# A change to a kernel

A Trainium2 kernel in raw Bass. Each change is traced through the code before it is run; then its result is given, and at the end why.

## The inputs

From the reference program:

~~~python
D_MODEL = 1024
BATCH = 1
SEQ = 512
DEPTH = 2
DEC_BATCH = 8
DEC_SEQ = 1
PAST_LEN = 256
PAGE_SIZE = 128
N_A = DEPTH // 2
N_B = DEPTH - N_A
HEAD_DIM = 64
N_HEADS = D_MODEL // (2 * HEAD_DIM)
QK_DIM = N_HEADS * 2 * HEAD_DIM
V_DIM = N_HEADS * 2 * HEAD_DIM
D_FF = ((8 * D_MODEL // 3 + 255) // 256) * 256
CONV_WIDTH = 31
ROPE_THETA = 10000.0
Q_BLOCK = 128
EPS = 1e-6
LAMBDA_STD = 0.1
kernel_name = "yoco_conformer_diffattn_step"
_drawn_inputs = setup_inputs
def setup_inputs(seed: int = 0) -> dict:
    key = jax.random.key(seed)
    ks = jax.random.split(key, 32)
    n_pages = PAST_LEN // PAGE_SIZE
    n_pool = (DEC_BATCH * n_pages * 5) // 4
    f32 = jnp.float32
    nrm = lambda k, shape, s: jax.random.normal(k, shape, f32) * s
    gain = lambda k, shape: 1.0 + 0.02 * jax.random.normal(k, shape, f32)
    page_table = jax.random.permutation(ks[5], n_pool)[:DEC_BATCH * n_pages]
    page_table = page_table.reshape(DEC_BATCH, n_pages).astype(jnp.int32)
    return {
        "x_prompt": nrm(ks[0], (BATCH, SEQ, D_MODEL), 1.0),
        "x_sample": nrm(ks[1], (DEC_BATCH, DEC_SEQ, D_MODEL), 1.0),
        "state_conv": nrm(ks[2], (N_A, DEC_BATCH, CONV_WIDTH - 1, D_MODEL), 0.5),
        "cache_k": nrm(ks[3], (n_pool, PAGE_SIZE, N_HEADS, 2 * HEAD_DIM), 1.0),
        "cache_v": nrm(ks[4], (n_pool, PAGE_SIZE, N_HEADS, 2 * HEAD_DIM), 1.0),
        "page_table": page_table,
        "norm_ffn": gain(ks[6], (DEPTH, 2, D_MODEL)),
        "ffn_w_in": nrm(ks[7], (DEPTH, 2, D_MODEL, 2 * D_FF), D_MODEL ** -0.5),
        "ffn_w_out": nrm(ks[8], (DEPTH, 2, D_FF, D_MODEL), D_FF ** -0.5),
        "norm_mix": gain(ks[9], (DEPTH, D_MODEL)),
        "conv_w_in": nrm(ks[10], (N_A, D_MODEL, 2 * D_MODEL), D_MODEL ** -0.5),
        "conv_b_in": nrm(ks[11], (N_A, 2 * D_MODEL), 0.02),
        "conv_dw": nrm(ks[12], (N_A, CONV_WIDTH, D_MODEL), CONV_WIDTH ** -0.5),
        "conv_dw_b": nrm(ks[13], (N_A, D_MODEL), 0.02),
        "conv_ln_g": gain(ks[14], (N_A, D_MODEL)),
        "conv_ln_b": nrm(ks[15], (N_A, D_MODEL), 0.02),
        "conv_w_out": nrm(ks[16], (N_A, D_MODEL, D_MODEL), D_MODEL ** -0.5),
        "conv_b_out": nrm(ks[17], (N_A, D_MODEL), 0.02),
        "kv_norm": gain(ks[18], (D_MODEL,)),
        "w_kv": nrm(ks[19], (D_MODEL, QK_DIM + V_DIM), D_MODEL ** -0.5),
        "w_q": nrm(ks[20], (N_B, D_MODEL, QK_DIM), D_MODEL ** -0.5),
        "lambda_q1": nrm(ks[21], (N_B, HEAD_DIM), LAMBDA_STD),
        "lambda_k1": nrm(ks[22], (N_B, HEAD_DIM), LAMBDA_STD),
        "lambda_q2": nrm(ks[23], (N_B, HEAD_DIM), LAMBDA_STD),
        "lambda_k2": nrm(ks[24], (N_B, HEAD_DIM), LAMBDA_STD),
        "subln_g": gain(ks[25], (N_B, 2 * HEAD_DIM)),
        "w_o": nrm(ks[26], (N_B, V_DIM, D_MODEL), V_DIM ** -0.5),
        "norm_final": gain(ks[27], (D_MODEL,)),
    }
def setup_inputs(seed=0):
    import zlib
    import numpy as np
    out = dict(_drawn_inputs(seed))
    spreads = {}
    factors = {'norm_ffn': 3.76,
     'norm_mix': 2.667,
     'conv_b_in': 2.754,
     'conv_ln_g': 3.259,
     'conv_ln_b': 2.867,
     'kv_norm': 2.906,
     'lambda_q1': 4.077,
     'lambda_k1': 6.874,
     'subln_g': 41.346,
     'norm_final': 9.702,
     'conv_b_out': 5.392}
    for name, (base, spread) in spreads.items():
        noise = np.random.default_rng([zlib.crc32(name.encode()), seed]).standard_normal(out[name].shape)
        drawn = base * np.exp(spread * noise) if base else spread * noise
        out[name] = __import__('jax').numpy.asarray(drawn.astype(out[name].dtype))
    for name, factor in factors.items():
        out[name] = (out[name] * factor).astype(out[name].dtype)
    return out
~~~

## The kernel

This version passes the check below. Parts that the changes do not touch are left out, as marked.

~~~python
import math
from contextlib import ExitStack
import numpy as np
import concourse.bass as bass
from concourse import mybir
from concourse.alu_op_type import AluOpType as ALU
F32 = mybir.dt.float32
F32R = mybir.dt.float32r
BF16 = mybir.dt.bfloat16
I32 = mybir.dt.int32
ACT = mybir.ActivationFunctionType
AX = mybir.AxisListType
P = 128
D = 1024
KD = D // P
SEQ = 512
NS = 8
T = SEQ + NS
HALF = T // 2
FF = 2816
KF = FF // P
HEADS = 8
HD = 64
CW = 31
PAST = 256
PAGE = 128
NPG = PAST // PAGE
# ... lines 28 to 32 left out
MIX = KF - KD
NEG = -1.0e30
# ... lines 35 to 41 left out
C_ID, C_ROT, C_MASK, C_PAIR, C_EVEN, C_ODD = 0, P, 2 * P, 3 * P, 3 * P + HD, 3 * P + HD + 1
NCST = C_ODD + 1
# ... lines 44 to 46 left out
    def __init__(self, kind, tiles, chunks, per, weights, j=0):
        self.kind, self.tiles, self.chunks, self.per, self.weights, self.j = kind, tiles, chunks, per, weights, j
# ... lines 49 to 67 left out
    for ph in phases:
        ph.chunk0, ph.unit0, ph.pair0, ph.h0 = chunk, unit, pairs, h
# ... lines 70 to 73 left out
        if ph.kind in ("up", "conv_in", "k", "q"):
# ... lines 75 to 81 left out
def trunk(nc, xT, vec_d, cst_d, rope_d, lam_d, stateT, state, cache_k, cache_v, pages, w_in, w_out, c_in, c_out,
          w_kv, w_q, w_o, y_d, conv_d, new_state_d, k_d, v_d, vs_d):
    q_dram = nc.dram_tensor("q_dram", (NS, D), F32, kind="Internal").ap()
    phases = plan(w_in, w_out, c_in, c_out, w_kv, w_q, w_o)
    KIND = {}
    for ph in phases:
        KIND.setdefault(ph.kind, []).append(ph)
    last_phase = phases[-1]
    with ExitStack() as ctx:
        def sb(name, shape, dt=F32):
            return ctx.enter_context(nc.sbuf_tensor(name, shape, dt))
        def sem(name):
            return ctx.enter_context(nc.semaphore(name))
# ... lines 95 to 103 left out
        where = {}
# ... lines 105 to 115 left out
        t_gate = place("t_gate", [P, 2, T])
# ... lines 117 to 119 left out
        cst = place("cst", [P, NCST])
# ... lines 121 to 133 left out
        mx_s = place("mx_s", [P, 4])
# ... lines 135 to 143 left out
        XG, HH, HL = where["xg_hi"][0], where["h_hi"][0], where["h_lo"][0]
        room = MIX * T * 4
        def over(base, size, items):
            made, at = [], base
            for name, shape in items:
                made.append(place(name, shape, at=at))
                at = where[name][1]
            assert at <= base + size, (items, at - base - size)
            return made
        lam_row, lam_prod = over(HH, room, [("lam_row", [1, 4, HD]), ("lam_prod", [1, 2, HD])])
        conv, made_0 = over(HL, room, [("conv", [P, KD, T]), ("made_0", [P, ACT_TAPS - 1, SEQ])])
        glu, conv_b, tail, diag, made_1 = over(HH, room, [
            ("glu", [P, 2, CW - 1 + T]), ("conv_b", [P, SEQ]), ("tail", [P, KD, CW - 1 + NS]), ("diag", [P, 2, PE_TAPS, P]),
            ("made_1", [P, ACT_TAPS, SEQ])])
        STATE_TILES = 4
        past, = over(HH + (KF - STATE_TILES) * T * 4, STATE_TILES * T * 4, [("past", [P, KD, CW - 1, NS])])
        weighed, = over(where["sq"][0], 2 * T * 4, [("weighed", [P, CW - 1, NS])])
# ... lines 161 to 180 stand in the diff
        unit = [ps_all[:, 2 * s:2 * s + 2, 0:HALF] for s in range(2)]
        ps_stat = ps_all[:, 4:6, 0:HALF]
        ps_rot = ps_all[:, 6:8, 0:HALF]
# ... lines 184 to 189 left out
        drained = sem("drained")
# ... lines 191 to 214 left out
        rope_done = sem("rope_done")
# ... lines 216 to 229 left out
        in_kt, in_vt = sem("in_kt"), sem("in_vt")
        vec_in = sem("vec_in")
        x_in = [sem(f"x_in{i}") for i in range(4)]
# ... lines 233 to 238 stand in the diff
        max_done = sem("max_done")
        exp_done = sem("exp_done")
        a_done = sem("a_done")
# ... lines 242 to 246 left out
        o_lo_made = sem("o_lo_made")
        kprod_done = sem("kprod_done")
        kred_done = sem("kred_done")
        d_new, d_scores, d_max, d_exp, d_weights = (sem(n) for n in ("d_new", "d_scores", "d_max", "d_exp", "d_weights"))
        d_turned, d_turned_read, d_out, d_squared, d_stat, d_normed = (
            sem(n) for n in ("d_turned", "d_turned_read", "d_out", "d_squared", "d_stat", "d_normed"))
# ... lines 253 to 271 left out
        def groups(engine, ph, body, first=False, last=False):
# ... lines 273 to 308 left out
        LN_DIRECT = 5
        ln_sq = [t_out[:, 0, :], t_out[:, 1, :], t_act[:, 1, :]]
        Q0 = KIND["q"][0].unit0
# ... lines 312 to 321 stand in the diff
            return diag[:, (m + i // PE_TAPS) % 2 if isinstance(m, int) else m, i % PE_TAPS, :]
        def v_slot(i):
            n = BATCH * NPG
            if i < n:
                return len(K_SLOTS) + i % len(V_FIRST), (i - len(V_FIRST) if i >= len(V_FIRST) else None)
            slot = i - n
            if slot < len(K_SLOTS):
                return slot, None
            first = slot - len(K_SLOTS)
            return slot, first + len(V_FIRST) if first + len(V_FIRST) < n else first
# ... lines 332 to 336 left out
        def _(sp):
            def load_chunk(ph, g, c):
                n = ph.chunk0 + 4 * g + c
                if not (isinstance(n, int) and n < 4):
                    wait_then_address(sp, weights_ready, n - 3)
                dst = raw[:, c, 0:ph.tiles * P].rearrange("p (k c) -> p k c", c=P)
                sp.dma_start(dst, ph.weights(g, c)).then_inc(raw_full[c], 16)
# ... lines 344 to 346 left out
            def load_page(i):
                if i >= len(K_SLOTS):
                    sp.wait_ge(kprod_done, i - len(K_SLOTS) + 1)
                s = i % len(K_SLOTS)
                sp.dma_start(K_SLOTS[s], page_of(i, cache_k)).then_inc(k_page_full[s], 16)
            def load_q(b):
                if b >= 2:
                    sp.wait_ge(kprod_done, NPG * (b - 1))
                sp.dma_start(qb[:, b % 2, :], q_dram[b:b + 1, :].broadcast_to([P, D])).then_inc(qb_full[b % 2], 16)
            def load_v_page(i):
                slot, before = v_slot(i)
                if slot < len(K_SLOTS) and before is None:
                    sp.wait_ge(kprod_done, NS * NPG)
                if before is not None:
                    sp.wait_ge(v_page_used, before + 1)
                sp.dma_start(V_ALL[slot], page_of(i, cache_v)).then_inc(v_page_full[i], 16)
            first_chunk = phases[0]
            sp.dma_start(vec[:, :], vec_d).then_inc(vec_in, 16)
            for i in range(len(x_in)):
                k = slice(i * KD // len(x_in), (i + 1) * KD // len(x_in))
                if i < 2:
                    half = slice(i * KD // 2, (i + 1) * KD // 2)
                    dst = raw[:, 0, i * KD // 2 * P:(i + 1) * KD // 2 * P].rearrange("p (k c) -> p k c", c=P)
                    sp.dma_start(dst, first_chunk.weights(0, 0)[:, half, :]).then_inc(raw_full[0] if i else first_half, 16)
                sp.dma_start(x[:, k, :], xT[:, k, :]).then_inc(x_in[i], 16)
            load_chunk(first_chunk, 0, 1)
            sp.dma_start(cst[:, :], cst_d).then_inc(inputs, 16)
            sp.dma_start(lam_row[0:1, :, :], lam_d).then_inc(inputs, 16)
            sp.dma_start(pages_s[0:1, :], pages).then_inc(inputs, 16)
            load_chunk(first_chunk, 0, 2)
            load_chunk(first_chunk, 0, 3)
            sp.dma_start(past[:, :, :, :], stateT).then_inc(in_state, 16)
            for ph in phases:
                if ph.kind == "o":
                    for c in range(4):
                        load_chunk(ph, 0, c)
# ... lines 383 to 394 stand in the diff
                        load_v_page(i)
                    for c in range(4):
                        load_chunk(ph, 1, c)
                elif ph.kind == "conv_in":
# ... lines 399 to 401 left out
                else:
                    groups(sp, ph, lambda g: [load_chunk(ph, g, c) for c in range(4)
                                              if not (ph is first_chunk and isinstance(g, int))], first=ph is first_chunk)
            sp.wait_ge(kv_out, N_KV_OUT)
            sp.wait_ge(out_done, N_OUT)
        @block.tensor
        def _(pe):
            def chunk(ph, g, c, between=(), tiles=None, halves=(0, 1)):
# ... lines 410 to 419 left out
                if part == 0 and not (isinstance(u, int) and u < 2):
                    pe.wait_ge(drained, u - 1)
                opening = isinstance(g, int) and g == 0 and (c < ph.per or ph.kind == "conv_out" and c == 1) and ph.kind != "v"
                last_v = ph.kind == "v" and g == ph.groups - 1 and c == 3
                for k in tiles:
# ... lines 425 to 439 left out
                    for i, (w, m) in enumerate(((w_hi, hi), (w_hi, lo), (w_lo, hi))):
                        for s in halves:
                            mm = nc.tensor.matmul(unit[slot][:, s, :], w[:, c % 2, k * P:(k + 1) * P],
# ... lines 443 to 448 left out
            def mean(m, src, out):
                for s in range(2):
                    mm = nc.tensor.matmul(out[:, s, :], ones_d[:, :], src[:, s * HALF:(s + 1) * HALF],
                                          start=m == 0, stop=m == KD - 1)
                return mm
            def tap_products(m):
# ... lines 455 to 458 left out
                for i in range(n):
                    if i % PE_TAPS == 0:
                        pe.wait_ge(diag_made, PE_TAPS * m + min(i + PE_TAPS, n))
                    mm = nc.tensor.matmul(ps_all[:, 4 + m % 2, :], diagonal(m, i), glu[:, m % 2, v + i:v + i + SEQ],
# ... lines 463 to 469 left out
            def layer_norm(made):
                tap_products(KD - 1)
                for m in range(KD - 3, KD):
                    mm = conv_mean(m)
# ... lines 474 to 480 left out
            def variance(sums, free):
# ... lines 482 to 486 left out
                for s in range(2):
                    mm = nc.tensor.matmul(ps_stat[:, s, :], ones_d[:, :], acc[:, s * HALF:(s + 1) * HALF], start=True, stop=True)
# ... lines 489 to 495 left out
            def turn_v(m):
# ... lines 497 to 501 left out
                for t in range(SEQ // P):
                    mm = nc.tensor.transpose(ps_all[:, 6, t * P:(t + 1) * P], t_gate[:, m % 2, t * P:(t + 1) * P],
                                             cst[:, C_ID:C_ID + P])
                mm.then_inc(v_turned, 1)
            def scores(s):
# ... lines 507 to 514 left out
                for c in range(2):
                    rows = slice(c * HD, (c + 1) * HD)
                    nc.tensor.matmul(ps_all[:, 2 * (s % 2) + c, 0:keys], qT[rows, h, t * P:(t + 1) * P],
                                     kT[rows, h, 0:keys], start=True, stop=False)
                for c in range(2):
                    mm = nc.tensor.matmul(ps_all[:, 2 * (s % 2) + c, keys - P:keys], ident_b[:, :], mask_b[:, :],
                                          start=False, stop=True)
                mm.then_inc(scores_done, 1)
            def turn_a(s):
# ... lines 524 to 526 left out
                for k in range(s % (SEQ // P) + 1):
                    mm = nc.tensor.transpose(ps_all[:, 4, k * P:(k + 1) * P],
                                             at_n[:, s % 2, k * P:(k + 1) * P], cst[:, C_ID:C_ID + P])
                mm.then_inc(aT_done, 1)
            def values(s):
# ... lines 532 to 535 left out
                for k in range(t + 1):
                    mm = nc.tensor.matmul(ps_all[:, 6, t * P:(t + 1) * P], aT[:, s % 2, k * P:(k + 1) * P],
                                          vT[:, h, k * P:(k + 1) * P], start=k == 0, stop=k == t)
                mm.then_inc(o_done, 1)
            def turn_o(h):
                pe.wait_ge(o_normed, h + 1)
                if h:
                    pe.wait_ge(o_lo_made, h)
                for t in range(SEQ // P):
# ... lines 545 to 571 stand in the diff
                pe.wait_ge(d_turned_read, b // BATCH + 1)
                pe.wait_ge(v_page_full[i], 16)
                for c in range(2):
                    mm = nc.tensor.matmul(ps_all[c * HD:(c + 1) * HD, 5, :], at_dec[g][:, b * HD:(b + 1) * HD],
                                          V_ALL[v_slot(i)[0]][:, c * SEQ:(c + 1) * SEQ],
                                          start=i == 0, stop=i == NS * NPG - 1)
                mm.then_inc(v_page_used, 1)
            def attention():
# ... lines 580 to 586 stand in the diff
                        scores(s + 2)
                    if s < STEPS:
# ... lines 589 to 611 stand in the diff
                pe.wait_ge(d_av_copied, 1)
                for h in range(HEADS):
                    at_f, c = h % 4 * P, h // 4
                    rows = slice(c * HD, (c + 1) * HD)
                    mm = nc.tensor.matmul(ps_all[:, 4 + c, h % 4 * NS:(h % 4 + 1) * NS], av[rows, at_f:at_f + P],
                                          cst[rows, C_ID + c * HD + h:C_ID + (c + 1) * HD:HEADS], start=True, stop=True)
                mm.then_inc(d_av_turned, 1)
                turn_o(HEADS - 1)
# ... lines 620 to 631 left out
            for ph in phases:
                if fresh(ph):
                    sums += KD
                def ramp():
                    half = KD // 2
# ... lines 637 to 683 left out
        def _(act):
# ... lines 685 to 691 left out
            def ahead(ph, g, c):
                to = coming(ph, g, c)
                if to:
                    round_hi(*to)
# ... lines 696 to 708 left out
            half = KD // 2 * P
# ... lines 710 to 774 left out
            def conv_in(ph):
# ... lines 776 to 821 left out
                for m in range(KD):
                    act.wait_ge(ln_scaled, m + 1)
                    nc.scalar.activation(t_act[:, m % 2, :], t_gate[:, m % 2, :], ACT.Silu, scale=col("ln_g", m),
                                         bias=col("ln_b", m)).then_inc(ln_done, 1)
# ... lines 826 to 832 left out
            def rotary(ph):
                r0, u0 = (0, K0) if ph.kind == "k" else (KD, Q0)
# ... lines 835 to 872 left out
            def attention():
                def exps(s):
# ... lines 875 to 878 left out
                    for c in range(2):
                        e = nc.scalar.activation(pr[:, s % 2, c, 0:keys], ps_all[:, 2 * (s % 2) + c, 0:keys], ACT.Exp,
                                                 bias=nmx[:, s % 2, c:c + 1],
                                                 accum_out=lsum[:, s // 4 % 2, s % 4, c:c + 1])
                    e.then_inc(exp_done, 1)
# ... lines 884 to 903 stand in the diff
                    if s < STEPS:
                        keys = (s % 4 + 1) * P
                        act.wait_ge(aT_done, s + 1)
                        nc.scalar.activation(aT[:, s % 2, 0:keys], ps_all[:, 4, 0:keys], ACT.Copy
                                             ).then_inc(aT_copied, 1)
                    if s - 1 in SCORES_AT:
# ... lines 910 to 916 stand in the diff
                        act.wait_ge(o_done, s)
                        o_t = ps_all[:, 6, t * P:(t + 1) * P]
                        nc.scalar.activation(junk[:, :], o_t, ACT.Square, accum_out=ssq[:, h % 2, t:t + 1])
                        nc.scalar.activation(o_raw[h % 2][:, t, :], o_t, ACT.Copy).then_inc(o_taken, 1)
                act.wait_ge(d_out, 1)
                nc.scalar.activation(dec_sq[:, :], dec_o[:, :], ACT.Square).then_inc(d_squared, 1)
                head_hi(HEADS - 1)
                act.wait_ge(d_normed, 1)
                nc.scalar.activation(h_hi[:, MIX:KF, SEQ:T], dec_n[:, :].rearrange("p (h b) -> p h b", h=HEADS),
                                     ACT.Copy, scale=sub_g[:, 0:1]).then_inc(o_hi_made, 1)
# ... lines 927 to 946 left out
        def _(dve):
            links = [0]
            def link(instruction):
                links[0] += 1
                instruction.then_inc(dve_self, 1)
                dve.wait_ge(dve_self, links[0])
# ... lines 953 to 959 left out
            def ahead(ph, g, c):
                to = coming(ph, g, c)
                if to:
                    split_lo(*to)
# ... lines 964 to 986 left out
            half = KD // 2 * P
# ... lines 988 to 1099 left out
            def conv_in(ph):
# ... lines 1101 to 1142 left out
                for i in range(1, KD - LN_DIRECT):
# ... lines 1144 to 1146 left out
                    nc.vector.tensor_tensor(acc[:, :], acc[:, :] if i > 1 else ln_sq[0], ln_sq[i], ALU.add).then_inc(ln_summed, 1)
# ... lines 1148 to 1152 left out
                for m in range(KD):
                    nc.vector.tensor_tensor(t_gate[:, m % 2, :], conv[:, m, :], rstd[:, :], ALU.mult).then_inc(ln_scaled, 1)
# ... lines 1155 to 1157 left out
            def rotary(ph):
                r0 = 0 if ph.kind == "k" else KD
                cs = cs_k if ph.kind == "k" else cs_q
                def sine(r):
                    dve.wait_ge(swapped[r % 2], 64 * (r // 2 + 1))
                    nc.vector.tensor_tensor(t_out[:, r % 2, :], t_out[:, r % 2, :], cs[:, 1, :], ALU.mult).then_inc(sin_done, 1)
# ... lines 1164 to 1169 stand in the diff
                        if ph.kind == "q":
                            nc.vector.scalar_tensor_tensor(halves(t_gate[:, r % 2, :]), unit[c % 2], SCALE, halves(rstd[:, :]),
# ... lines 1172 to 1179 stand in the diff
                            sine(r - 1)
                if ph.kind == "k":
                    sine(r0 + KD - 1)
                else:
                    attention(ph, sine)
            def v(ph):
                for g in range(ph.groups):
                    for c in range(4):
# ... lines 1188 to 1192 left out
                        if m < 2:
                            dve.wait_ge(rope_done, KD - 1 + m)
# ... lines 1195 to 1197 left out
                        scaled(t_gate[:, m % 2, :], m % 2).then_inc(drained, 1)
# ... lines 1199 to 1203 left out
            def attention(ph, sine):
                def maxima(s):
                    keys = (s % 4 + 1) * P
                    dve.wait_ge(scores_done, s + 1)
                    nc.vector.tensor_reduce(nmx[:, s % 2, :], ps_all[:, 2 * (s % 2):2 * (s % 2) + 2, 0:keys], AX.X, ALU.max,
                                            negate=True).then_inc(max_done, 1)
                def combine(s):
                    e, keys = s % 2, (s % 4 + 1) * P
                    dve.wait_ge(exp_done, s + 1)
                    both = lsum[:, s // 4 % 2, s % 4, :]
# ... lines 1214 to 1217 left out
                    nc.vector.scalar_tensor_tensor(at_n[:, e, 0:keys], pr[:, e, 1, 0:keys], coef[:, e:e + 1], pr[:, e, 0, 0:keys],
                                                   ALU.mult, ALU.add).then_inc(a_done, 1)
                def own_scores():
                    dve.wait_ge(rope_done, 2 * KD)
                    nc.vector.memset(z_dec[:, :, :, :], 0.0).then_inc(d_new, 1)
                    dve.wait_ge(d_new, 1)
                    for c in range(2):
                        rows = slice(c * HD, (c + 1) * HD)
                        nc.vector.scalar_tensor_tensor(z_dec[rows, :, :, c].rearrange("p b h -> p h b"), qT[rows, :, SEQ:T], float(D),
                                                       kT[rows, :, SEQ:T], ALU.mult, ALU.mult).then_inc(d_new, 1)
# ... lines 1228 to 1234 stand in the diff
                    link(nc.vector.reciprocal(mx_s[rows, 3:4], mx_s[rows, 2:3]))
                    link(nc.vector.tensor_tensor(mx_s[rows, 0:1], mx_s[rows, 3:4], pairco[rows, :], ALU.mult))
                    nc.vector.tensor_scalar(p_dec[rows, :], p_dec[rows, :], mx_s[rows, 0:1], None, ALU.mult).then_inc(d_weights, 1)
                def take_weights(n):
                    mine = slice(n * BATCH, (n + 1) * BATCH)
                    dve.wait_ge(d_turned, n + 1)
                    dve.wait_ge(d_cleared, 2)
                    half, step = HD // 2, HD + HEADS
                    for g in range(NPG):
# ... lines 1244 to 1251 stand in the diff
                def multiply(i):
                    b, g = divmod(i, NPG)
# ... lines 1254 to 1259 stand in the diff
                    b, g = divmod(i, NPG)
                    dve.wait_ge(kprod_done, i + 1)
                    nc.vector.tensor_reduce(s_dec[:, g, b, :], kprod[:, :].rearrange("p (j d) -> p j d", d=HD), AX.X,
                                            ALU.add).then_inc(kred_done, 1)
                def head_var(h):
                    l0 = lsum[:, h % 2, :, 0]
                    link(nc.vector.scalar_tensor_tensor(var[:, 0:SEQ // P], l0, EPS, l0, ALU.mult, ALU.mult))
                    dve.wait_ge(o_taken, SEQ // P * (h + 1))
                    nc.vector.scalar_tensor_tensor(var[:, 0:SEQ // P], ssq[:, h % 2, :], 1.0 / P, var[:, 0:SEQ // P],
                                                   ALU.mult, ALU.add).then_inc(o_var, 1)
                def head_lo(h):
                    dve.wait_ge(o_hi_made, h + 1)
# ... lines 1272 to 1279 stand in the diff
                    if s - 1 in SCORES_AT:
                        sample_maxima(SCORES_AT.index(s - 1))
                    if s in TURN_AT:
                        sample_weights(TURN_AT.index(s))
                    if 0 <= i < NS * NPG:
                        multiply(i)
                    if s + 2 < STEPS:
                        maxima(s + 2)
                    if 0 <= i < NS * NPG:
                        reduce(i)
                    h, t = divmod(s - 5, 4)
                    if t == 0 and h >= 0:
                        head_var(h)
# ... lines 1293 to 1299 stand in the diff
                    if s in TURN_AT:
                        take_weights(TURN_AT.index(s))
                dve.wait_ge(v_page_used, NS * NPG)
                nc.vector.tensor_copy(av[:, :], ps_all[:, 5, :]).then_inc(d_av_copied, 1)
                head_var(HEADS - 1)
                head_lo(HEADS - 2)
                dve.wait_ge(d_av_turned, 1)
                dve.wait_ge(d_turned_read, 2)
                nc.vector.tensor_tensor(halves(dec_o[:, :]), ps_all[:, 4:6, 0:HD // 2], halves(own[:, :]), ALU.add).then_inc(d_out, 1)
                head_lo(HEADS - 1)
                dve.wait_ge(d_stat, 1)
                nc.vector.tensor_scalar(var[0:HD, 0:1], ps_all[0:HD, 4, 0:1], D / P, EPS, ALU.mult, ALU.add).then_inc(d_inv, 1)
                dve.wait_ge(d_spread, 1)
                nc.vector.tensor_tensor(dec_n[:, :], ps_all[:, 4, 0:HD], dec_o[:, :], ALU.mult).then_inc(d_normed, 1)
                dve.wait_ge(o_hi_made, HEADS + 1)
                nc.vector.scalar_tensor_tensor(h_lo[:, MIX:KF, SEQ:T], dec_n[:, :].rearrange("p (h b) -> p h b", h=HEADS),
                                               sub_g[:, 0:1], h_hi[:, MIX:KF, SEQ:T], ALU.mult, ALU.subtract).then_inc(o_lo_made, 1)
# ... lines 1317 to 1336 left out
        def _(pool):
# ... lines 1338 to 1366 left out
            def add_products():
# ... lines 1368 to 1371 left out
                for m in range(KD):
# ... lines 1373 to 1380 left out
                    pool.dma_start(p[0], p[2], accum_op=ALU.add).then_inc(four_added, 16)
# ... lines 1382 to 1385 left out
                    pool.dma_start(p[4], p[6], accum_op=ALU.add).then_inc(three_added, 16)
                    pool.wait_ge(four_added, 16 * (m + 1))
                    pool.wait_ge(three_added, 16 * (m + 1))
                    pool.dma_start(p[0], p[4], accum_op=ALU.add).then_inc(seven_added, 16)
            def load_for(ph):
# ... lines 1391 to 1394 left out
                elif ph.kind == "q":
                    pool.dma_start(cs_q[:, :, :], rope_d).then_inc(in_rope[1], 16)
                    pool.wait_ge(kv_out, N_KV_OUT)
                    pool.dma_start(kT[:, :, :], k_d).then_inc(in_kt, 16)
            def rotary(ph):
                r0, u0 = (0, K0) if ph.kind == "k" else (KD, Q0)
                cs, out = (cs_k, k_new) if ph.kind == "k" else (cs_q, qT)
                def both(r):
                    pool.wait_ge(sin_done, r + 1)
                    pool.wait_ge(cos_done, r + 1)
                    nc.gpsimd.tensor_tensor(out[:, r - r0, :], t_act[:, r % 2, :], t_out[:, r % 2, :], ALU.add
# ... lines 1406 to 1414 stand in the diff
                        pool.dma_start(vT[:, :, t * P:(t + 1) * P], v_d[t * P:(t + 1) * P, :].rearrange("p (h f) -> p h f", f=P)
                                       ).then_inc(in_vt, 16)
                both(r0 + KD - 1)
            def attention():
                pool.wait_ge(chunk_used, KIND["o"][0].chunk0)
                for g in range(NPG):
                    nc.gpsimd.memset(at_dec[g][:, :], 0.0).then_inc(d_cleared, 1)
                def head_power(h):
# ... lines 1423 to 1425 left out
                    nc.gpsimd.tensor_tensor(o_raw[h % 2], o_raw[h % 2], inv[:, 0:SEQ // P].unsqueeze(2).broadcast_to([P, SEQ // P, P]),
                                            ALU.mult).then_inc(o_normed, 1)
# ... lines 1428 to 1430 left out
                power(1, HD).then_inc(d_inv, 1)
# ... lines 1432 to 1450 left out
def kernel(**inputs):
# ... lines 1452 to 1457 left out
    rows = np.concatenate([a[n].reshape(-1, P) for n in (
# ... lines 1459 to 1462 left out
    cst = np.concatenate([np.eye(P, dtype=f32), rot, np.where(i[None, :] > i[:, None], NEG, 0.0).astype(f32),
# ... lines 1464 to 1499 left out
~~~

## The check

Each version is built for the chip and then run in the instruction-level simulator with its race detector on. The run must end, and the outputs must be finite and agree with the reference within bounds. A version can fail by a data race, a semaphore race, a deadlock, NaN or inf, wrong values, a read of memory that it has not written, or a refusal by the build. The simulator fills memory that was never written with NaN and refuses most reads of bytes that still belong to an earlier tile.

## Change 1, to the kernel above

~~~diff
--- before.py
+++ after.py
@@ -161,20 +161,21 @@
         k_new, = over(HL, room, [("k_new", [P, KD, T])])
         cs_k, v_tok = over(HH, room, [("cs_k", [P, 2, T]), ("v_tok", [P, KD, SEQ])])
         qT, cs_q, pr = over(HL, room, [("qT", [P, KD, T]), ("cs_q", [P, 2, T]), ("pr", [P, 2, 2, SEQ])])
-        kT, at_n, aT, s_dec, p_dec, an_dec = over(HH, room, [
+        kT, at_n, aT, s_dec, p_dec, an_dec, q_last = over(HH, room, [
             ("kT", [P, KD, T]), ("at_n", [P, 2, SEQ]), ("aT", [P, 2, SEQ]), ("s_dec", [P, NPG, NS, 2 * HEADS]),
-            ("p_dec", [P, PAST + 1]), ("an_dec", [P, NS, HEADS])])
+            ("p_dec", [P, PAST + 1]), ("an_dec", [P, NS, HEADS]), ("q_last", [P, 3, NS])])
         page, = over(XG, 2 * KD * T * 4, [("page", [P, 8, D])])
         vT, = over(HH + room, KD * T * 4, [("vT", [P, KD, T])])
         page_4, = over(where["cs_q"][0], 2 * T * 4, [("page_4", [P, D])])
         tg0 = where["t_gate"][0]
-        qb, kprod = over(tg0, 6 * T * 4, [("qb", [P, 2, D]), ("kprod", [P, D])])
-        av, = over(tg0, 2 * D * 4, [("av", [P, SEQ])])
+        spare, kprod = over(tg0, 6 * T * 4, [("spare", [P, 2, D]), ("kprod", [P, D])])
+        av, = over(where["kprod"][0], D * 4, [("av", [P, SEQ])])
+        qb, q_row = page[:, 6:8, :], page[0:NS, 5, :]
         own, dec_o, dec_sq, dec_n, z_dec = over(where["sq"][0], T * 4, [
             (n, [P, HD]) for n in ("own", "dec_o", "dec_sq", "dec_n")] + [("z_dec", [P, NS, HEADS, 2])])
         at_dec = [place("at_dec0", [P, NS * HD], at=where["acc"][0]), place("at_dec1", [P, NS * HD], at=where["sq"][0] + T * 4)]
         K_SLOTS = [page[:, i, :] for i in range(4)]
-        V_FIRST = [page[:, i, :] for i in range(4, 8)] + [page_4[:, :]]
+        V_FIRST = [page[:, 4, :], page[:, 5, :], spare[:, 0, :], spare[:, 1, :], page_4[:, :]]
         V_ALL = K_SLOTS + V_FIRST
         BATCH = NS // 2
         ps_all = ctx.enter_context(nc.psum_tensor("ps_all", [P, 8, 512], F32))
@@ -233,6 +234,7 @@
         k_page_full = [sem(f"k_page_full{s}") for s in range(4)]
         v_page_full = [sem(f"v_page_full{i}") for i in range(NS * NPG)]
         q_turned, q_copied, q_stored = sem("q_turned"), sem("q_copied"), sem("q_stored")
+        last_swapped, last_step, last_roped = sem("last_swapped"), sem("last_step"), sem("last_roped")
         qb_full = [sem(f"qb_full{s}") for s in range(2)]
         v_page_used = sem("v_page_used")
         scores_done = sem("scores_done")
@@ -312,10 +314,11 @@
         K0 = KIND["k"][0].unit0
         V0 = KIND["v"][0].unit0
         STEPS = HEADS * (SEQ // P)
-        K_FROM = 4
-        SCORES_AT = (K_FROM + BATCH * NPG, K_FROM + NS * NPG)
+        K_FROM = 2
+        SCORES_AT = (K_FROM + BATCH * NPG, 20)
         TURN_AT = tuple(s + 2 for s in SCORES_AT)
-        V_FROM = STEPS - NS * NPG
+        SAMPLE_BANK = (5, 7)
+        V_AT = tuple(range(13, 21)) + tuple(range(24, 32))
         def shares(m):
             return LAST_TAPS if isinstance(m, int) and m == KD - 1 else (DVE_TAPS, PE_TAPS, ACT_TAPS)
         def diagonal(m, i):
@@ -383,12 +386,12 @@
                     sp.wait_ge(chunk_used, ph.chunk0)
                     for i in range(NS * NPG):
                         load_page(i)
-                        if i == len(K_SLOTS) - 1:
+                        if i == 1:
                             sp.wait_ge(q_stored, 16)
-                            load_q(0)
-                            load_q(1)
-                        elif i >= len(K_SLOTS) and i % NPG == 1:
+                        if i % NPG == 1:
                             load_q(i // NPG)
+                        if i == BATCH * NPG:
+                            sp.wait_ge(rope_done, 2 * KD)
                         if BATCH * NPG <= i < BATCH * NPG + len(V_FIRST):
                             load_v_page(i - BATCH * NPG)
                     for i in range(len(V_FIRST), NS * NPG):
@@ -545,27 +548,29 @@
                     mm = nc.tensor.transpose(ps_all[:, 7, t * P:(t + 1) * P], o_raw[h % 2][:, t, :], cst[:, C_ID:C_ID + P])
                 mm.then_inc(o_turned, 1)
             def turn_q():
-                pe.wait_ge(rope_done, 2 * KD)
+                pe.wait_ge(rope_done, 2 * KD - 1)
+                pe.wait_ge(last_roped, 1)
                 for h in range(HEADS):
-                    mm = nc.tensor.transpose(ps_all[0:NS, 5 + 2 * (h // 4), h % 4 * P:(h % 4 + 1) * P], qT[:, h, SEQ:T],
-                                             cst[:, C_ID:C_ID + P])
+                    mm = nc.tensor.transpose(ps_all[0:NS, 5 + 2 * (h // 4), h % 4 * P:(h % 4 + 1) * P],
+                                             qT[:, h, SEQ:T] if h < HEADS - 1 else q_last[:, 2, :], cst[:, C_ID:C_ID + P])
                 mm.then_inc(q_turned, 1)
             def sample_scores(n):
                 rows, mine = slice(n * HD, (n + 1) * HD), slice(n * BATCH, (n + 1) * BATCH)
-                pe.wait_ge(o_lo_made, (SCORES_AT[n] - 8) // 4 + 1)
+                if n:
+                    pe.wait_ge(o_lo_made, (SCORES_AT[n] - 8) // 4 + 1)
                 pe.wait_ge(kred_done, BATCH * NPG * (n + 1))
                 for g in range(NPG):
-                    nc.tensor.matmul(ps_all[rows, 7, g * P:(g + 1) * P], s_dec[:, g, mine].rearrange("p b j -> p (b j)"),
+                    nc.tensor.matmul(ps_all[rows, SAMPLE_BANK[n], g * P:(g + 1) * P], s_dec[:, g, mine].rearrange("p b j -> p (b j)"),
                                      cst[:, C_ID:C_ID + P], start=True, stop=True)
-                nc.tensor.matmul(ps_all[rows, 7, PAST:PAST + 1], z_dec[:, mine].rearrange("p b h c -> p (b h c)"),
+                nc.tensor.matmul(ps_all[rows, SAMPLE_BANK[n], PAST:PAST + 1], z_dec[:, mine].rearrange("p b h c -> p (b h c)"),
                                  ones_d[:, 0:1], start=True, stop=True).then_inc(d_scores, 1)
             def turn_samples(n):
                 rows, half = slice(n * HD, (n + 1) * HD), HD // 2
                 pe.wait_ge(d_weights, n + 1)
                 for g in range(NPG):
-                    nc.tensor.matmul(ps_all[:, 7, g * HD:g * HD + half], p_dec[rows, g * P:(g + 1) * P],
+                    nc.tensor.matmul(ps_all[:, SAMPLE_BANK[n], g * HD:g * HD + half], p_dec[rows, g * P:(g + 1) * P],
                                      cst[rows, C_PAIR + n * half:C_PAIR + (n + 1) * half], start=True, stop=True)
-                nc.tensor.matmul(ps_all[:, 7, 2 * HD:2 * HD + half], p_dec[rows, PAST:PAST + 1].broadcast_to([HD, P]),
+                nc.tensor.matmul(ps_all[:, SAMPLE_BANK[n], 2 * HD:2 * HD + half], p_dec[rows, PAST:PAST + 1].broadcast_to([HD, P]),
                                  cst[rows, C_PAIR + n * half:C_PAIR + (n + 1) * half], start=True, stop=True).then_inc(d_turned, 1)
             def sample_values(i):
                 b, g = divmod(i, NPG)
@@ -580,7 +585,11 @@
                 pe.wait_ge(in_kt, 16)
                 pe.wait_ge(mask_made, 2)
                 scores(0)
+                pe.wait_ge(drained, Q0 + KD)
+                nc.tensor.matmul(ps_all[:, 5, 0:NS], cst[:, C_ROT:C_ROT + P], t_gate[:, (KD - 1) % 2, SEQ:T], start=True, stop=True
+                                 ).then_inc(last_swapped, 1)
                 scores(1)
+                turn_q()
                 pe.wait_ge(in_vt, 16 * (SEQ // P))
                 for s in range(STEPS + 1):
                     if s + 2 < STEPS:
@@ -589,23 +598,20 @@
                         turn_a(s)
                     if s >= 1:
                         values(s - 1)
-                    if s == 1:
-                        turn_q()
                     h, t = divmod(s - 7, 4)
                     if t == 0 and 0 <= h < HEADS - 1:
                         if h == 0:
                             pe.wait_ge(q_copied, 2)
-                        for n in range(2):
-                            if TURN_AT[n] < s <= TURN_AT[n] + 4:
-                                pe.wait_ge(d_turned_read, n + 1)
+                        if TURN_AT[1] < s <= TURN_AT[1] + 4:
+                            pe.wait_ge(d_turned_read, 2)
                         turn_o(h)
                     if s in SCORES_AT:
                         pe.wait_ge(d_new, 3)
                         sample_scores(SCORES_AT.index(s))
                     if s in TURN_AT:
                         turn_samples(TURN_AT.index(s))
-                    if V_FROM <= s < STEPS:
-                        sample_values(s - V_FROM)
+                    if s in V_AT:
+                        sample_values(V_AT.index(s))
                 o = KIND["o"][0]
                 pe.wait_ge(exp_done, STEPS)
                 chunk(o, 0, 0, tiles=range(KD // 2), halves=(0,))
@@ -884,20 +890,19 @@
                 def copy_q():
                     act.wait_ge(q_turned, 1)
                     for i in range(2):
-                        nc.scalar.activation(kprod[0:NS, i * SEQ:(i + 1) * SEQ], ps_all[0:NS, 5 + 2 * i, :], ACT.Copy
+                        nc.scalar.activation(q_row[:, i * SEQ:(i + 1) * SEQ], ps_all[0:NS, 5 + 2 * i, :], ACT.Copy
                                              ).then_inc(q_copied, 1)
                     act.wait_ge(q_copied, 2)
-                    act.dma_start(q_dram, kprod[0:NS, :]).then_inc(q_stored, 16)
+                    act.dma_start(q_dram, q_row).then_inc(q_stored, 16)
                 def head_hi(h):
                     act.wait_ge(o_turned, h + 1)
                     nc.scalar.activation(h_hi[:, MIX + h, 0:SEQ], ps_all[:, 7, :], ACT.Copy, scale=sub_g[:, 0:1]
                                          ).then_inc(o_hi_made, 1)
                 exps(0)
+                copy_q()
                 for s in range(STEPS + 1):
                     if s + 1 < STEPS:
                         exps(s + 1)
-                    if s == 2:
-                        copy_q()
                     h, t = divmod(s - 8, 4)
                     if t == 0 and 0 <= h < HEADS - 1:
                         head_hi(h)
@@ -910,7 +915,7 @@
                         n = SCORES_AT.index(s - 1)
                         rows = slice(n * HD, (n + 1) * HD)
                         act.wait_ge(d_max, n + 1)
-                        nc.scalar.activation(p_dec[rows, :], ps_all[rows, 7, 0:PAST + 1], ACT.Exp, bias=mx_s[rows, 1:2],
+                        nc.scalar.activation(p_dec[rows, :], ps_all[rows, SAMPLE_BANK[n], 0:PAST + 1], ACT.Exp, bias=mx_s[rows, 1:2],
                                              accum_out=mx_s[rows, 2:3]).then_inc(d_exp, 1)
                     if 1 <= s <= STEPS:
                         h, t = divmod(s - 1, 4)
@@ -1164,6 +1169,9 @@
                 for g in range(ph.groups):
                     for c in range(4):
                         r = r0 + 4 * g + c
+                        last_q = ph.kind == "q" and r == r0 + KD - 1
+                        if last_q:
+                            sine(r - 1)
                         dve.wait_ge(chunk_used, ph.chunk0 + 4 * g + c + 1)
                         if r >= 2:
                             dve.wait_ge(rope_done, r - 1)
@@ -1172,8 +1180,9 @@
                                                            ALU.mult, ALU.mult).then_inc(drained, 1)
                         else:
                             scaled(t_gate[:, r % 2, :], c % 2).then_inc(drained, 1)
-                        if not (ph.kind == "q" and r == r0 + KD - 1):
-                            ahead(ph, g, c)
+                        if last_q:
+                            continue
+                        ahead(ph, g, c)
                         if r == r0:
                             dve.wait_ge(in_rope[ph.kind == "q"], 16)
                         else:
@@ -1228,7 +1237,7 @@
                 def sample_maxima(n):
                     rows = slice(n * HD, (n + 1) * HD)
                     dve.wait_ge(d_scores, n + 1)
-                    nc.vector.tensor_reduce(mx_s[rows, 1:2], ps_all[rows, 7, 0:PAST + 1], AX.X, ALU.max, negate=True).then_inc(d_max, 1)
+                    nc.vector.tensor_reduce(mx_s[rows, 1:2], ps_all[rows, SAMPLE_BANK[n], 0:PAST + 1], AX.X, ALU.max, negate=True).then_inc(d_max, 1)
                 def sample_weights(n):
                     rows = slice(n * HD, (n + 1) * HD)
                     dve.wait_ge(d_exp, n + 1)
@@ -1244,8 +1253,8 @@
                         first = (n * BATCH * step - n * HD, n * HD)
                         to = at_dec[g][:, first[0]:first[0] + BATCH * step].rearrange("p (b c) -> p b c", c=step)
                         nc.vector.tensor_copy(to[:, :, first[1]:first[1] + HEADS],
-                                              ps_all[:, 7, g * HD:g * HD + half].rearrange("p (b h) -> p b h", b=BATCH))
-                    link(nc.vector.tensor_copy(an_dec[:, mine, :], ps_all[:, 7, 2 * HD:2 * HD + half].rearrange("p (b h) -> p b h", b=BATCH)))
+                                              ps_all[:, SAMPLE_BANK[n], g * HD:g * HD + half].rearrange("p (b h) -> p b h", b=BATCH))
+                    link(nc.vector.tensor_copy(an_dec[:, mine, :], ps_all[:, SAMPLE_BANK[n], 2 * HD:2 * HD + half].rearrange("p (b h) -> p b h", b=BATCH)))
                     nc.vector.tensor_tensor(own[:, :].rearrange("p (h b) -> p h b", h=HEADS)[:, :, mine],
                                             an_dec[:, mine, :].rearrange("p b h -> p h b"), v_s[:, :, mine], ALU.mult
                                             ).then_inc(d_turned_read, 1)
@@ -1254,6 +1263,8 @@
                     dve.wait_ge(k_page_full[i % len(K_SLOTS)], 16 * (i // len(K_SLOTS) + 1))
                     if g == 0:
                         dve.wait_ge(qb_full[b % 2], 16 * (b // 2 + 1))
+                    if i == 0:
+                        dve.wait_ge(rope_done, 2 * KD)
                     nc.vector.tensor_tensor(kprod[:, :], K_SLOTS[i % len(K_SLOTS)], qb[:, b % 2, :], ALU.mult
                                             ).then_inc(kprod_done, 1)
                 def reduce(i):
@@ -1272,8 +1283,14 @@
                     nc.vector.scalar_tensor_tensor(h_lo[:, MIX + h, 0:SEQ], ps_all[:, 7, :], sub_g[:, 0:1], h_hi[:, MIX + h, 0:SEQ],
                                                    ALU.mult, ALU.subtract).then_inc(o_lo_made, 1)
                 maxima(0)
+                dve.wait_ge(drained, Q0 + KD)
+                late = t_gate[:, (KD - 1) % 2, SEQ:T]
+                nc.vector.tensor_tensor(q_last[:, 0, :], late, cs_q[:, 0, SEQ:T], ALU.mult).then_inc(last_step, 1)
+                dve.wait_ge(last_swapped, 1)
+                nc.vector.tensor_tensor(q_last[:, 1, :], ps_all[:, 5, 0:NS], cs_q[:, 1, SEQ:T], ALU.mult).then_inc(last_step, 1)
+                dve.wait_ge(last_step, 2)
+                nc.vector.tensor_tensor(q_last[:, 2, :], q_last[:, 0, :], q_last[:, 1, :], ALU.add).then_inc(last_roped, 1)
                 maxima(1)
-                sine(2 * KD - 1)
                 for s in range(STEPS):
                     i = s - K_FROM
                     combine(s)
@@ -1293,7 +1310,9 @@
                     h, t = divmod(s - 8, 4)
                     if t == 0 and h >= 0:
                         head_lo(h)
-                    if s == 0:
+                    if s == 1:
+                        sine(2 * KD - 1)
+                    if s == STEPS - 4:
                         ahead(ph, ph.groups - 1, 3)
                     if s == 3:
                         own_scores()
@@ -1406,9 +1425,12 @@
                                             ).then_inc(rope_done, 1)
                 pool.wait_ge(in_rope[ph.kind == "q"], 16)
                 for r in range(r0, r0 + KD):
+                    last_q = ph.kind == "q" and r == r0 + KD - 1
+                    if last_q:
+                        both(r - 1)
                     pool.wait_ge(drained, u0 + r - r0 + 1)
                     nc.gpsimd.tensor_tensor(t_act[:, r % 2, :], t_gate[:, r % 2, :], cs[:, 0, :], ALU.mult).then_inc(cos_done, 1)
-                    if r > r0:
+                    if r > r0 and not last_q:
                         both(r - 1)
                     t = r - r0 - 2
                     if ph.kind == "q" and 0 <= t < SEQ // P:
~~~

### Trace

1. The diff, hunk by hunk.
- Placements: `q_last` [P,3,NS] joins the HH tenants. `spare` takes the bytes of the old `qb`, `av` moves onto `kprod`, `qb` becomes `page[:, 6:8, :]` and `q_row` becomes `page[0:NS, 5, :]`. `V_FIRST` is page 4, page 5, spare 0, spare 1, `page_4`.
- Semaphores: `last_swapped`, `last_step`, `last_roped`.
- Schedule: `K_FROM` 2, `SCORES_AT` (10, 20), `TURN_AT` (12, 22), `SAMPLE_BANK` (5, 7), `V_AT` 13..20 and 24..31.
- SP: `load_q` at odd i, and a `rope_done` wait at i=8.
- PE: `turn_q` moves before the loop with head 7 from `q_last`, plus a small rotation matmul into bank 5. The sample banks change.
- ACT: `copy_q` follows `exps(0)` and writes `q_row`.
- DVE: `sine(14)` precedes the last drain, a short rope path covers the 8 sample columns, `sine(15)` moves to s=1, the last `ahead` to s=28.
- Pool: `both(14)` precedes the last cosine.

2. Does `q_last` fit? 16640 + 4096 + 4096 + 1024 + 1056 (`p_dec`'s 1028 rounded up to 32) + 256 + 96 = 27264 bytes against room = 14·520·4 = 29120. The earlier pair `cs_k`, `v_tok` ends at 20544, so `q_last` (27168..27264) misses it. `h_hi[:, MIX + h]` starts at 29120, beyond it.

3. Does the reordered rotary deadlock at r=15? DVE runs `sine(14)`, needing swapped[0] at 512, then `rope_done` 14, then drains tile 15. Pool at r=14 does its cosine and `both(13)`, giving 14. At r=15 it does `both(14)`, needing `sin_done` 15, which DVE gives before waiting on anything from Pool's r=15. `continue` skips the old `sine(r - 1)`, so each sine is issued once. The swap issue lies in ACT lines left out; nothing printed makes swap 14 depend on drain 15.

4. The short rope path. PE: `scores(0)`, wait `drained` Q0+8, matmul into bank 5 columns 0:8, `scores(1)`, then `turn_q` waiting `last_roped` 1. DVE: `maxima(0)` needs only `scores(0)`, then product 0 from `late`, wait `last_swapped`, product 1 with one PSUM input, wait `last_step` 2, sum. The Trainium skill's Vector engine page says that DVE's drain does not make a same-engine read-after-write safe; here `last_step` supplies the wait. DVE's bank 5 read finishes before `turn_q` writes bank 5, by `last_roped`. No cycle. Each product stays on its own partitions, and the add matches `both`.

5. Is the rotation right in value? The main path swaps by DMA and multiplies by `cs[:, 1]`; the new one multiplies `C_ROT` by `t_gate`. They agree if `rot` only permutes. The definitions of `rot` and the rope table are left out, so this is not decided by printed lines. It remains the one value risk.

6. `q_row` lies in the xg region. ACT writes it after `q_turned` 1, whose transposes follow every q matmul on PE; the Trainium skill's tensor engine page says matmuls complete in program order. So the xg readers are done. Banks 5 and 7 are read by ACT, and PE touches bank 7 next at s=7, after `q_copied` 2. Bank 5's next write is at s=10, also after it.

7. SP by hand. i=0,1: pages 0,1, wait `q_stored`, `load_q(0)`. i=3: `load_q(1)`. i=5: `load_page(5)` and `load_q(2)` both wait `kprod_done` 2, which frees qb slot 0. i=7: `load_q(3)` waits 4. i=8: page 8 waits 5, then `rope_done` 16, then V 0. i=12 loads V 4 into `page_4`. Is SP stuck before DVE can multiply? Of what SP loads, multiply 0 needs page 0 and qb 0 only, both issued at i≤1. Page 15 waits `kprod_done` 12, met at s=13.

8. Overlaps in t_gate/t_act/t_out, each 4160 bytes. `spare` is 0..8192, `kprod` 8192..12288, so `kprod` covers t_act's last 128 bytes and most of t_out. Multiply 0 at s=2 waits `rope_done` 16, after `both(15)` has read both. `sine(15)` is at the end of s=1, so the wait can be met. V 2 and V 3 overwrite t_gate: PE's small read is ordered by `last_swapped` through DVE to `kprod_done` 5, the swap DMA by `swapped` through `sine(15)` to `rope_done` 16. `page_4` over `cs_q` follows the same wait.

9. `q_row` bytes become V 1 at i=9. SP waited `q_stored` 16 at i=1, so the store has read them. qb slots 6 and 7 are no longer V slots.

10. V reuse: V 5, 6, 7 wait `v_page_used` 1, 2, 3 (PE s=13, 14, 15). V 8..11 wait `kprod_done` 16 (s=17). V 12, 13, 14 wait 6, 7, 8 (s=18..20). V 15 maps to slot 7 with before=3, wait 4. PE consumes V 8 at s=24. Each wait precedes its consumer without a cycle.

11. Bank 5 for batch half 0. s=10: `sample_scores(0)` waits `kred_done` 8, given by `reduce(7)` at DVE s=9. s=11: DVE maximum, then ACT exp after `d_max`. s=12: `turn_samples(0)` waits `d_weights` 1, which follows `d_exp`, so both readers have finished. `take_weights(0)` reads and raises `d_turned_read`; `sample_values(0)` at s=13 waits for 1. Afterwards only the accumulation writes bank 5, so no later start clears its bits, and the two c halves lie in different quadrants. The PSUM page's zero-region rule is kept.

12. Bank 7 for half 1: s=20 waits `o_lo_made` 4, from `head_lo(3)` at DVE s=20, after `maxima(22)`, whose scores PE issued earlier that step. `turn_o(4)` at s=23 waits `d_turned_read` 2. The dropped waits concern half 0, now absent from bank 7.

13. `at_dec`: half 0 reads columns 0..255; `take_weights(1)` writes from 288 on. Disjoint while V 0..7 run.

14. `av` on `kprod`: `reduce(15)` at s=17 is its last reader, and `kred_done` 16 reaches PE before `v_page_used` 16. PE reads `av` after `d_av_copied`.

15. Moved `ahead`: PE's first o chunk comes after the loop and s=28 lies within `range(STEPS)`. SP's o chunks 0..3 need at most `weights_ready` chunk0, meaning the q chunks, while chunk 4 follows all V loads. No earlier consumer is printed.

16. Weighing: no unordered access or cycle appears. The riskiest new access is V 2 and V 3 over t_gate, closed by `sp.wait_ge(rope_done, 2 * KD)`. The residual doubt is the unseen sign in `rot`, which would give wrong values. The forecast is a pass.

Verdict before the run: it passes the check (chance of passing: 77 in 100).

### Result

The version passed the check. It also gave the right result on a Trainium2 chip.

## Why change 1 passed

A near version failed with a data race:

~~~text
RaceCondition: Single-core race (core 0)
READ(t_gate_60) without proper synchronization with prior op WRITE(t_gate_60) which is DVE instruction #758, but this READ is only synchronized with DVE instructions through #756.
Prior Instruction I-12622 : DVE TensorScalarPtr wait:S[rope_done]>=14 out=[dt.float32@t_gate_60_set+520:[[1040, 128], [1, 520]]] in=[dt.float32@ps_all_set+1024:[[4096, 128], [512, 2], [1, 260]], 0.125, dt.float32@rstd_57_set:[[520, 128], [1, 520]]] op0=AluOpType.mult reverse0=False op1=AluOpType.mult reverse1=False apply_transpose=False is_tensor_scalar_addr=False is_scalar_tensor_tensor=True is_tensor_tensor_scan=False negate_second_output=False  update:S[drained]++1
[cut]
~~~

From that version to this one (the hunks that bear on the fault; 4 others are left out):

~~~diff
--- before.py
+++ after.py
@@ -1279,4 +1284,5 @@
                                                    ALU.mult, ALU.subtract).then_inc(o_lo_made, 1)
                 maxima(0)
+                dve.wait_ge(drained, Q0 + KD)
                 late = t_gate[:, (KD - 1) % 2, SEQ:T]
                 nc.vector.tensor_tensor(q_last[:, 0, :], late, cs_q[:, 0, SEQ:T], ALU.mult).then_inc(last_step, 1)
~~~

The easiest place to break was the new DVE read of `late = t_gate[:, (KD - 1) % 2, SEQ:T]`. DVE itself wrote that tile in the last q drain. Only `maxima(0)` is printed between the two, and its one wait is on PE's `scores_done`. The line that keeps it right is `dve.wait_ge(drained, Q0 + KD)`.

The near version lacks that line. Its message names the prior write as I-12622 on DVE: `wait:S[rope_done]>=14`, output at `t_gate_60_set+520` (half 1, which is `(KD - 1) % 2`), scale 0.125, `update:S[drained]++1`. That is drain 15. The READ was synchronized only through DVE #756, while the write is #758. The message does not name the reader. The repair points to the first `q_last` product: the printed hunk adds only a DVE wait just before it, while PE's rotation matmul has its own `pe.wait_ge(drained, Q0 + KD)`, which the printed hunk does not add.

The rule comes from the message and from the Trainium skill's Vector engine page, which says DVE's drain does not make a same-engine read-after-write safe. The near version's four other differing hunks are not printed; the note above the diff counts them as not bearing on the fault.

The trace in hindsight. The forecast was right, but the deciding wait was passed over. Step 4 cites the right rule, applies it only to `last_step`, and goes straight to "product 0 from `late`" without closing that read against DVE's own drain 15 by `dve.wait_ge(drained, Q0 + KD)`. Step 16 names V 2 and V 3 instead.

Step 11 is false in "Afterwards only the accumulation writes bank 5": the closing matmuls into `ps_all[:, 4 + c, ...]` write bank 5 for c = 1. They follow `pe.wait_ge(d_av_copied, 1)`, so the accumulated values are already copied.

Steps 3 and 5 rested on left-out lines (the swap issue, `rot`); step 8 on the unprinted order of `t_act` and `t_out`. The pass settles the deadlock and value doubts of 3 and 5.

To carry over. When a change adds a DVE read of a tile that DVE itself wrote shortly before, look in DVE's own stream for a wait that proves that write complete, directly or through another engine that waited for it, or for an explicit drain; another engine's wait on the same semaphore does not by itself cover it.
